# A change to a kernel

A Trainium2 kernel in raw Bass for eight cores. Each change is traced through the code before it is run; then its result is given, and at the end why.

## The inputs

From the reference program:

~~~python
D_MODEL = 1024
BATCH = 8
SEQ = 2048
DEPTH = 1
EPS = 1e-6
MLA_HEADS = 8
MLA_NOPE = 64
MLA_ROPE = 32
MLA_VDIM = 64
MLA_Q_RANK = 384
MLA_KV_RANK = 256
MLA_QK = MLA_NOPE + MLA_ROPE
MLA_WIDTH = MLA_HEADS * MLA_VDIM
ROPE_THETA = 10000.0
Q_BLOCK = 128
GLA_HEADS = 4
GLA_DK = D_MODEL // 2
GLA_DV = D_MODEL
GLA_HK = GLA_DK // GLA_HEADS
GLA_HV = GLA_DV // GLA_HEADS
GLA_GATE_RANK = 16
GLA_GATE_NORM = 16.0
GLA_CHUNK = 64
SPLITS = (MLA_Q_RANK, MLA_KV_RANK, MLA_ROPE, MLA_WIDTH,
          GLA_DK, GLA_DK, GLA_DV, GLA_GATE_RANK, GLA_DV,
          D_MODEL, D_MODEL)
D_IN = sum(SPLITS)
def setup_inputs(seed: int = 0) -> dict:
    key = jax.random.key(seed)
    ks = jax.random.split(key, 20)
    def w(k, shape, fan_in):
        return jax.random.normal(k, shape, jnp.float32) * fan_in ** -0.5
    def gain(k, shape):
        return 1.0 + 0.02 * jax.random.normal(k, shape, jnp.float32)
    x = jax.random.normal(ks[0], (BATCH, SEQ, D_MODEL), jnp.float32)
    positions = (jnp.arange(SEQ, dtype=jnp.int32)[None, :]
                 + jax.random.randint(ks[1], (BATCH, 1), 0, 64, dtype=jnp.int32))
    return {
        'x': x,
        'positions': positions,
        'g_in': gain(ks[2], (DEPTH, D_MODEL)),
        'w_in': w(ks[3], (DEPTH, D_MODEL, D_IN), D_MODEL),
        'g_q': gain(ks[4], (DEPTH, MLA_Q_RANK)),
        'w_uq': w(ks[5], (DEPTH, MLA_Q_RANK, MLA_HEADS * MLA_QK), MLA_Q_RANK),
        'g_kv': gain(ks[6], (DEPTH, MLA_KV_RANK)),
        'w_ukv': w(ks[7], (DEPTH, MLA_KV_RANK, MLA_HEADS * (MLA_NOPE + MLA_VDIM)), MLA_KV_RANK),
        'w_gla_gate': w(ks[8], (DEPTH, GLA_GATE_RANK, GLA_DK), GLA_GATE_RANK),
        'b_gla_gate': 0.01 * jax.random.normal(ks[9], (DEPTH, GLA_DK), jnp.float32),
        'g_gla': gain(ks[10], (DEPTH, GLA_HV)),
        'w_proj_mla': w(ks[11], (DEPTH, MLA_WIDTH, D_MODEL), MLA_WIDTH),
        'w_proj_gla': w(ks[12], (DEPTH, GLA_DV, D_MODEL), GLA_DV),
        'w_out': w(ks[13], (DEPTH, D_MODEL, D_MODEL), D_MODEL),
        'g_final': gain(ks[14], (D_MODEL,)),
    }
~~~

## The kernel

This version passes the check below. Parts that the changes do not touch are left out, as marked.

~~~python
import math
import numpy as np
import concourse.bass as bass
import concourse.mybir as mybir
from concourse.bass_utils import run_bass_kernel_spmd
F32 = mybir.dt.float32
BF16 = mybir.dt.bfloat16
I32 = mybir.dt.int32
AF = mybir.ActivationFunctionType
ALU = mybir.AluOpType
DSZ = {F32: 4, BF16: 2, I32: 4}
S = 2048
D = 1024
NT = 16
NC4 = 4
EPS = 1e-6
DIN = 6320
C_CQ, C_CKV, C_KR, C_ZM, C_QG, C_KG, C_VG, C_ALR, C_ZG, C_GM, C_GG = (
    0, 384, 640, 672, 1184, 1696, 2208, 3232, 3248, 4272, 5296)
NXB = 4
NPT = 3
UNITS = 40
SCALE = 96.0 ** -0.5
TWO_PI = 2 * math.pi
C1 = 6.28125
C2 = TWO_PI - C1
class Arena:
    def __init__(self, nc, nbytes):
        self.t = nc.alloc_sbuf_tensor("arena", [128, nbytes // 4], F32)
        self.nbytes = nbytes
        self.top = 0
        self.views = {F32: self.t}
    def at(self, off, dtype, n):
        sz = DSZ[dtype]
        assert off % 4 == 0 and off + n * sz <= self.nbytes, ("SBUF arena overflow", off, n * sz, self.nbytes)
        if dtype not in self.views:
            self.views[dtype] = self.t.bitcast(dtype)
        return self.views[dtype][:, off // sz: off // sz + n]
    def tile(self, dtype, n, align=64):
        off = (self.top + align - 1) // align * align
        self.top = off + n * DSZ[dtype]
        return self.at(off, dtype, n)
class Banks:
    def __init__(self, nc):
        self.full = [nc.alloc_semaphore(f"bank{b}_full") for b in range(8)]
        self.drained = [nc.alloc_semaphore(f"bank{b}_drained") for b in range(8)]
        self.n_full = [0] * 8
        self.n_drained = [0] * 8
        self.of = {}
    def take(self, key, b, drains=1, fills=1):
        before = self.n_drained[b]
        self.n_full[b] += fills
        self.n_drained[b] += drains
        self.of[key] = (b, self.n_full[b], before, self.n_drained[b])
class Engine:
    def __init__(self, e):
        self.e = e
        self.seen = {}
    def wait_ge(self, sem, value):
        if value > self.seen.get(sem.name, 0):
            self.seen[sem.name] = value
            self.e.wait_ge(sem, value)
BLOCKS = ("qg", "kg", "vg0", "vg1", "zg0", "zg1", "zm", "wpm", "gm0", "gm1", "pg0", "gg0", "pg1", "gg1", "wo0", "wo1")
def r3(ap, a):
    return ap.rearrange("p (a b) -> p a b", a=a)
def k3(dram2d):
    return dram2d.rearrange("(kc p) n -> p kc n", p=128)
PIECES = {"lat": 8, "sm": 8, "X1": 3, "X2": 3, "q": 3, "k": 2, "v": 4, "qg": 8, "kg": 8}
def group(key):
    n = PIECES[key[0]]
    return [("F", key, k) for k in range(n)]
def order_front():
    def quarters(c):
        q0 = group(("lat", c, 0))
        if c > 0:
            q0 += group(("k", 0, c - 1)) + group(("v", 0, c - 1))
        q0 += group(("lat", c, 1)) + [("ones", c, 0)]
        q1 = group(("lat", c, 2)) + [("ones", c, 1)] + group(("lat", c, 3))
        q2 = [("ones", c, 2)] + group(("lat", c, 4)) + [("ones", c, 3)] + group(("sm", c)) + [("ones", c, 4)]
        q3 = group(("q", 0, c)) + group(("X1", c)) + group(("X2", c)) if c < 3 else []
        return [q0, q1, q2, q3]
    beside = {0: [("sin", 1)], 1: [("rtr", 0, 0), ("rtr", 0, 1)],
              2: [("rtr", 1, 0), ("rtr", 1, 1), ("rtr", 2, 0), ("rtr", 2, 1)], 3: [("rtr", 3, 0), ("rtr", 3, 1)]}
    out = [("xs", 0), ("xn", 0), ("xs", 1), ("sin", 0)]
    for t in range(NT):
        if t + 1 < NT:
            out.append(("xn", t + 1))
        out += [("xt", t), ("xc", t)]
        out += quarters(t // 4 - 1)[t % 4] if t >= 4 else beside[t]
        if t + 2 < NT:
            out.append(("xs", t + 2))
    for part in quarters(3):
        out += part
    return out
def attention_units():
    return [(p, c, hh, k) for p in range(4) for c in range(NC4) for hh in range(2) for k in range(2 * c + 2)]
N_QKG = (6, 7, 7, 12)
def order_attention():
    units = attention_units()
    qkg = [(w, l, c) for c in range(NC4) for l in range(4) for w in ("qg", "kg")]
    out = []
    fill, done, cost, total = [], 0, 0.0, 1.0
    def weight(u):
        p, c, hh, k = units[u]
        return 0.6 + 0.6 if k == 2 * c + 1 else 1.0
    ends = [v for v, (p, c, hh, k) in enumerate(units) if k == 2 * c + 1]
    for u in range(len(units) + 5):
        if u < len(units):
            if u % UNITS == 0:
                p = u // UNITS
                groups = []
                if p == 0:
                    groups += [("X1", 3), ("X2", 3), ("q", 0, 3), ("k", 0, 3), ("v", 0, 3)]
                mine = [qkg.pop(0) for _ in range(N_QKG[p])]
                if p + 1 < 4:
                    for c in range(NC4):
                        groups += [("q", p + 1, c), mine.pop(0), ("k", p + 1, c), ("v", p + 1, c)]
                groups += mine
                out += fill[done:]
                fill, done, cost = [f for g in groups for f in group(g)], 0, 0.0
                total = sum(weight(v) for v in range(u, u + UNITS))
            out.append(("S", u))
        if u - 3 in ends:
            out.append(("rcp", ends.index(u - 3)))
        if 2 <= u < len(units) + 2:
            out.append(("PV", u - 2))
        if u - 4 in ends:
            out.append(("scale", ends.index(u - 4)))
        if u < len(units):
            cost += weight(u)
            until = min(len(fill), int(math.ceil(len(fill) * cost / total)))
            out += fill[done:until]
            done = until
    return out
def order_gates():
    chains = [(c, l) for c in range(NC4) for l in range(4)]
    out = []
    for i in range(2 * NT):
        out.append(("vg", i // 2, i % 2))
        if i % 2 == 0:
            j = i // 2
            out += [("gate",) + chains[j], ("gexp",) + chains[j], ("gln",) + chains[j], ("scan",) + chains[j]]
            if j > 0:
                out += [("gexps",) + chains[j - 1], ("gmul",) + chains[j - 1]]
    out += [("gexps",) + chains[-1], ("gmul",) + chains[-1]]
    return out
def order_gla():
    zg = [("zg", m, c) for c in range(NC4) for m in range(8)]
# ... lines 149 to 152 left out
    for i in range(2 * NT + 3):
        if done < len(groups):
            out.append(groups[done])
            done += 1
        if i + 1 < 2 * NT - 2:
            out.append(("kst", i + 1))
        if i < 2 * NT:
            out.append(("st0", i))
        if 0 <= i - 1 < 2 * NT:
            out.append(("st1", i - 1))
        if 0 <= i - 2 < 2 * NT:
            out.append(("st2a", i - 2))
        if 0 <= i - 3 < 2 * NT:
            out.append(("st2b", i - 3))
    return out + groups[done:]
def order_merge():
    return [(which, m, c) for which in ("ym", "yg") for m in range(8) for c in range(NC4)]
def build_program():
    nc = bass.Bass("TRN2", target_bir_lowering=False)
    def din(name, shape, dt=F32):
        return nc.dram_tensor(name, shape, dt, kind="ExternalInput").ap()
# ... lines 174 to 178 left out
    wsm_d = din("w_small", [128, 8 * 128])
    wblk_d = din("w_blocks", [len(BLOCKS) * 128, 4096])
    gq_d = din("g_q", [128, 3])
    wuq_d = din("w_uq", [128, 3 * 768])
    gkv_d = din("g_kv", [128, 2])
    wukv_d = din("w_ukv", [128, 2 * 1024])
    wgg_d = din("w_gla_gate", [16, 512])
    bgg_d = din("b_gla_gate", [128, 4])
    ggla_d = din("g_gla", [128, 2])
    gfin_d = din("g_final", [1, D])
    out_d = nc.dram_tensor("out", [S, D], F32, kind="ExternalOutput").ap()
    A = Arena(nc, 212736)
    psum = nc.alloc_psum_tensor("psum", [128, 4096], F32)
    psum_b = psum.bitcast(BF16)
    B = Banks(nc)
    def bank(i):
        return psum[:, i * 512:(i + 1) * 512]
    def bank2(i):
        return r3(psum[:, i * 512:(i + 2) * 512], 2)
    def bank_b(i):
        return psum_b[:, i * 1024:(i + 1) * 1024]
    hT = r3(A.tile(BF16, 8 * S), 8)
    slots = [A.tile(BF16, 4096) for _ in range(4)]
    off_oT = (A.top + 63) // 64 * 64
    oT = r3(A.tile(BF16, 4 * S), 4)
    junk = A.tile(BF16, D)
    ident_b = A.tile(BF16, 128)
    ident_f = A.tile(F32, 128)
    ones_b = A.tile(BF16, 128)
    maskb = A.tile(BF16, 128)
    mask01 = A.tile(BF16, 128)
    eps_t = A.tile(F32, 1)
    half_t = A.tile(F32, 1)
    mhalf = A.tile(F32, 2)
    lnq_t = A.tile(F32, 1)
    sign_t = A.tile(F32, 1)
    gq_t = A.tile(F32, 3)
    gkv_t = A.tile(F32, 2)
    ggl_t = A.tile(F32, 2)
    nbg_t = A.tile(F32, 4)
    dec = r3(A.tile(F32, 4 * NT), 4)
    posi = A.tile(I32, NT)
    posf = A.tile(F32, NT)
    freqrow = A.tile(F32, 16)
    st0 = A.tile(F32, 3 * NT)
    ss4 = [A.tile(F32, 6) for _ in range(2)]
    iota_i = junk.bitcast(I32)[:, 0:128]
    base = (A.top + 63) // 64 * 64
    o_Q, o_V, o_PT, o_rc, o_K = 0, 16384, 28672, 34816, 38912
    o_cq, o_ckv, o_QR, o_wuq, o_wukv, o_qg, o_kg, o_end = 55296, 67584, 75776, 83968, 88576, 92672, 109056, 125440
    assert base + o_end <= A.nbytes, (base + o_end, A.nbytes)
    def at(off, dtype, n):
        return A.at(base + off, dtype, n)
    Qall = r3(at(o_Q, BF16, 4 * S), 4)
    alr = at(o_Q, F32, S)[96:128, :]
    wga = at(o_Q + 8192, F32, 512)[96:128, :]
    V = [r3(at(o_V + 6144 * i, BF16, NT * 192), NT) for i in range(2)]
    PT = [r3(at(o_PT + 2048 * i, BF16, 1024), 2) for i in range(NPT)]
    rc = [at(o_rc + 2048 * i, F32, 512) for i in range(2)]
    Kall = r3(at(o_K, BF16, 4 * S), 4)
    cqT = r3(at(o_cq, BF16, 3 * S), 3)
    ckvT = r3(at(o_ckv, BF16, 2 * S), 2)
    QR = [at(o_QR + 4096 * i, BF16, S) for i in range(2)]
    wuq = r3(at(o_wuq, BF16, 3 * 768), 3)
    wukv = r3(at(o_wukv, BF16, 2 * 1024), 2)
    qgT = r3(at(o_qg, BF16, 4 * S), 4)
    kgT = r3(at(o_kg, BF16, 4 * S), 4)
    cosT = A.at(off_oT, F32, S)
    sinT = A.at(off_oT + 8192, F32, S)
    rep = [at(o_Q + 8192, F32, S), at(o_K + 8192, F32, S)]
    ang = [at(o_QR + 2048 * i, F32, 512) for i in range(4)]
    ang_i = [at(o_QR + 2048 * i, I32, 512) for i in range(4)]
    sq = [at(o_V + 6144 + 1024 * i, BF16, 512) for i in range(4)]
    rtmp = [at(o_V + 10240 + 2048 * i, F32, 512) for i in range(4)]
    krope = at(o_rc, BF16, S)
    krt = [slots[i].bitcast(F32)[:, 1536:2048] for i in range(2)]
    xs = [at(o_qg + 4096 * i, F32, D) for i in range(NXB)]
    xn = [at(o_kg + 2048 * i, BF16, D) for i in range(2)]
    gin_bc = at(o_kg + 4096, F32, D)
    ropet = [at(o_kg + 8192 + 2048 * i, F32, 512) for i in range(4)]
    gA = [at(o_K + 2048 * i, F32, 512) for i in range(2)]
    gB = [at(o_K + 4096 + 2048 * i, F32, 512) for i in range(2)]
    gC = [at(o_K + 8192 + 2048 * i, F32, 512) for i in range(2)]
# ... lines 262 to 264 left out
    zu = [at(o_K + 1024 * i, BF16, 512) for i in range(3)]
    vg = r3(at(o_cq, BF16, NT * 1024), NT)
    Sbf = [[r3(at(o_wukv + 2048 * p + 1024 * i, BF16, 512), 2) for i in range(2)] for p in range(2)]
    zgT = r3(at(0, BF16, 8 * S), 8)
    Sst = [r3(at(32768 + 2048 * p, F32, 512), 2) for p in range(2)]
    AmT = [r3(at(36864 + 512 * i, BF16, 256), 2) for i in range(2)]
    kstT = [r3(at(37888 + 512 * i, BF16, 256), 2) for i in range(2)]
    ogn = [junk[:, 512 * i:512 * (i + 1)] for i in range(2)]
    mT = r3(at(o_qg, BF16, 8 * S), 8)
    woutb = r3(at(o_K, BF16, 8 * D), 2)
    yt = [at(32768 + 2048 * i, F32, 512) for i in range(2)]
    yu = [at(36864 + 1024 * i, BF16, 512) for i in range(2)]
    xf = [at(o_cq + 4096 * i, F32, D) for i in range(NXB)]
    oout = [at(o_cq + 16384 + 4096 * i, F32, D) for i in range(2)]
    gfin_bc = at(o_cq + 24576, F32, D)
    slots.append(at(o_cq + 28672, BF16, 4096))
    fst = st0
    UN = attention_units()
    FRONT, ATTN, GATES, GLA, MERGE = order_front(), order_attention(), order_gates(), order_gla(), order_merge()
    NU = len(UN)
    ENDS = [u for u, (p, c, hh, k) in enumerate(UN) if k == 2 * c + 1]
    def unit_n0(u):
        p, c, hh, k = UN[u]
        return 256 if k == 2 * c + 1 else 0
    def block_of(u):
        p, c, hh, k = UN[u]
        return (p * NC4 + c) * 2 + hh
    def block_ends(u):
        p, c, hh, k = UN[u]
        return k == 2 * c + 1
    n_misc = 0
    for st in FRONT + ATTN:
        if st[0] == "xt":
            B.take(st, 2)
        elif st[0] == "rtr":
            B.take(st, n_misc % 2)
            n_misc += 1
        elif st[0] == "ones" and st[2] in (0, 3):
            B.take(("norm",) + (st[1], (2, 4)[st[2] // 3]), n_misc % 2)
            n_misc += 1
        elif st[0] == "F" and st[2] == 0:
            if st[1][0] == "lat":
                B.take(st[1], 3 + st[1][2])
            else:
                B.take(st[1], n_misc % 2)
                n_misc += 1
        elif st[0] == "S":
            B.take(st, 2 + 2 * (st[1] % 2))
        elif st[0] == "PV" and block_ends(st[1]):
            n = block_of(st[1])
            B.take(("O", n), 6 + n % 2, fills=0)
    evac = {}
    for st in GATES:
        if st[0] == "vg":
            B.take(st, len(evac) % 3)
            evac[st] = ("dve", "act")[len(evac) % 2]
        elif st[0] == "gate":
            B.take(st, 3 + (st[1] * 4 + st[2]) % 4)
    n_z = 0
    for st in GLA:
        if st[0] in ("zg", "zm"):
# ... lines 326 to 337 left out
    for n, st in enumerate(MERGE):
# ... lines 339 to 343 left out
    sem = nc.alloc_semaphore
# ... lines 345 to 349 left out
    W = {}
    def load(name, slot, after, kcn=8):
        n_loads[slot] += 1
        i = BLOCKS.index(name)
        W[name] = (slot, n_loads[slot], r3(slots[slot], kcn), slots[slot], wblk_d[i * 128:(i + 1) * 128, :], after)
    load("qg", 2, None)
# ... lines 356 to 359 left out
    load("zg1", 3, ("kg", 3, 3))
    load("zm", 0, ("vg", NT - 1, 0))
    load("wpm", 1, ("vg", NT - 1, 1), 4)
    load("gm0", 2, ("zg", 3, 3))
    load("gm1", 3, ("zg", 7, 3))
    load("pg0", 4, None)
    load("gg0", 0, ("zm", 3, 3))
    load("pg1", 1, ("y", "ym", 7, 3))
    load("gg1", 2, ("g", "ym", 3, 3))
    wcq = [r3(slots[0][:, 1024 * j:1024 * (j + 1)], 8) for j in range(3)]
    wckv = r3(slots[1][:, 0:2048], 8)
    wsm = r3(slots[1][:, 2048:3072], 8)
    g_const, v_const, g_vones, g_gcon = sem("g_const"), sem("v_const"), sem("g_vones"), sem("g_gcon")
    d_xs = [sem(f"d_xs{i}") for i in range(NXB)]
    d_gin, d_pos, d_small = sem("d_gin"), sem("d_pos"), sem("d_small")
    a_xss, g_xms, g_xrs, v_xn = sem("a_xss"), sem("g_xms"), sem("g_xrs"), sem("v_xn")
    v_ang, a_sin = sem("v_ang"), sem("a_sin")
    a_sq, p_ones, a_lln, a_lrs = sem("a_sq"), sem("p_ones"), sem("a_lln"), sem("a_lrs")
    v_w = sem("v_w")
    v_kr1, v_kr, v_qr = sem("v_kr1"), sem("v_kr"), sem("v_qr")
    d_k0 = [sem(f"d_k0_{c}") for c in range(NC4)]
    d_q0 = [sem(f"d_q0_{c}") for c in range(NC4)]
    d_k1 = sem("d_k1")
    d_q = [None] + [sem(f"d_q{p}") for p in range(1, 4)]
    p_pv, a_rln, a_rc = sem("p_pv"), sem("a_rln"), sem("a_rc")
    d_wga, d_gla = sem("d_wga"), sem("d_gla")
    a_gexp, a_gln, v_scan, a_dec, a_gB, a_gC = (
        sem("a_gexp"), sem("a_gln"), sem("v_scan"), sem("a_dec"), sem("a_gB"), sem("a_gC"))
    v_qmul, v_kmul = sem("v_qmul"), sem("v_kmul")
    v_kst, a_sbf, a_oss, g_oms, g_ors = sem("v_kst"), sem("a_sbf"), sem("a_oss"), sem("g_oms"), sem("g_ors")
    v_zm, g_wg, v_yu, v_mT = sem("v_zm"), sem("g_wg"), sem("v_yu"), sem("v_mT")
    d_gfin = sem("d_gfin")
    d_wout = [sem("d_wout0"), sem("d_wout1")]
    d_xf = [sem(f"d_xf{i}") for i in range(NXB)]
    a_fss, a_fln, a_frs, v_oo = sem("a_fss"), sem("a_fln"), sem("a_frs"), sem("v_oo")
    d_out = [sem("d_out0"), sem("d_out1")]
    def full(key):
        b, n, _, _ = B.of[key]
        return B.full[b], n
    def drained(key):
        b, _, _, after = B.of[key]
        return B.drained[b], after
    LAST_O = [("O", 30), ("O", 31)]
    LAST_OT = ("ot", 2 * NT - 1)
    def sp_program(engine):
        e = Engine(engine)
        def load_x(t):
            engine.dma_start(out=xs[t % NXB], in_=x_d[t * 128:(t + 1) * 128, :]).then_inc(d_xs[t % NXB], 16)
        engine.dma_start(out=posi, in_=pos_d).then_inc(d_pos, 16)
        load_x(0)
        engine.dma_start(out=gin_bc, in_=gin_d.to_broadcast([128, D])).then_inc(d_gin, 16)
        for t in range(1, NXB):
            load_x(t)
        engine.dma_start(out=gq_t, in_=gq_d).then_inc(d_small, 16)
        engine.dma_start(out=gkv_t, in_=gkv_d).then_inc(d_small, 16)
# ... lines 415 to 417 left out
        for c in range(NC4):
            sl = slice(c * 512, (c + 1) * 512)
            e.wait_ge(v_kr, c + 1)
            for hf in range(2):
                engine.dma_start(out=Kall[64 + 16 * hf:80 + 16 * hf, 0:2, sl], in_=krope[32 * hf:32 * hf + 16, sl].unsqueeze(1).to_broadcast([16, 2, 512])).then_inc(d_k0[c], 16)
            if c < 3:
                e.wait_ge(v_qr, 2 * c + 2)
                for h in range(2):
                    for hf in range(2):
                        engine.dma_start(out=Qall[64 + 16 * hf:80 + 16 * hf, h, sl], in_=QR[hf][16 * h:16 * h + 16, sl]).then_inc(d_q0[c], 16)
        e.wait_ge(*full(("rtr", 3, 0)))
        e.wait_ge(*full(("rtr", 3, 1)))
        for hf in range(2):
            engine.dma_start(out=Kall[64 + 16 * hf:80 + 16 * hf, 2:4, :], in_=krope[32 * hf:32 * hf + 16, :].unsqueeze(1).to_broadcast([16, 2, S])).then_inc(d_k1, 16)
        e.wait_ge(v_qr, 8)
        sl = slice(3 * 512, 4 * 512)
        for h in range(2):
            for hf in range(2):
                engine.dma_start(out=Qall[64 + 16 * hf:80 + 16 * hf, h, sl], in_=QR[hf][16 * h:16 * h + 16, sl]).then_inc(d_q0[3], 16)
        e.wait_ge(g_gcon, 1)
        engine.dma_start(out=wga[16:32, :], in_=wgg_d).then_inc(d_wga, 16)
        engine.dma_start(out=nbg_t, in_=bgg_d).then_inc(d_gla, 16)
        engine.dma_start(out=ggl_t, in_=ggla_d).then_inc(d_gla, 16)
        for p in range(1, 4):
            if p >= 2:
                e.wait_ge(p_pv, UNITS * (p - 1))
            for h in range(2 * p, 2 * p + 2):
                for hf in range(2):
                    engine.dma_start(out=Qall[64 + 16 * hf:80 + 16 * hf, h % 4, :], in_=QR[hf][16 * h:16 * h + 16, :]).then_inc(d_q[p], 16)
        e.wait_ge(*drained(LAST_OT))
        engine.dma_start(out=gfin_bc, in_=gfin_d.to_broadcast([128, D])).then_inc(d_gfin, 16)
        for t in range(NXB):
            engine.dma_start(out=xf[t], in_=x_d[t * 128:(t + 1) * 128, :]).then_inc(d_xf[t], 16)
# ... lines 451 to 463 left out
    def pool_program(engine):
        e = Engine(engine)
        TT = engine.tensor_tensor
        def load_slot(name):
            slot, _, _, dst, src, after = W[name]
            if after is not None:
                e.wait_ge(*full(after))
            engine.dma_start(out=dst, in_=src).then_inc(d_slot[slot], 16)
        engine.iota(iota_i, [[1, 128]], base=0, channel_multiplier=-1).then_inc(g_const, 1)
        for j in range(16):
            fj = float(np.float32(10000.0) ** np.float32(-j / 16.0))
# ... lines 475 to 485 left out
        for st in FRONT:
# ... lines 487 to 495 left out
            elif st[0] == "xs":
# ... lines 497 to 500 left out
                e.wait_ge(g_xms, t + 1)
                TT(out=rs, in0=ms, in1=mhalf[:, 0:1], op=ALU.pow).then_inc(g_xrs, 1)
        e.wait_ge(v_kr, 4)
        e.wait_ge(*full(("norm", 3, 4)))
# ... lines 505 to 515 left out
        engine.tensor_scalar(out=nbg_t, in0=nbg_t, scalar1=-1.0, scalar2=None, op0=ALU.mult).then_inc(g_gcon, 1)
        load_slot("zg0")
        load_slot("zg1")
        e.wait_ge(p_pv, NU)
        engine.memset(rmask, 1.0).then_inc(g_gcon, 1)
        e.wait_ge(g_gcon, 3)
# ... lines 522 to 524 left out
        for u in range(2 * NT):
# ... lines 526 to 530 left out
            e.wait_ge(g_oms, u + 1)
            TT(out=ss[:, 4:6], in0=ss[:, 2:4], in1=mhalf[:, 0:2], op=ALU.pow).then_inc(g_ors, 1)
        load_slot("gm1")
        e.wait_ge(*drained(LAST_OT))
        load_slot("pg0")
        load_slot("gg0")
        def gains(name):
            slot, n, w = W[name][0:3]
            e.wait_ge(d_slot[slot], 16 * n)
            for par in range(2):
                half = w.rearrange("p (k two) n -> p k two n", two=2)[:, :, par, :]
                engine.tensor_scalar(out=half, in0=half, scalar1=ggl_t[:, par:par + 1], scalar2=None, op0=ALU.mult).then_inc(g_wg, 1)
# ... lines 543 to 550 left out
    def pe_program(engine):
        e = Engine(engine)
        def bank_free(key):
            b, _, before, _ = B.of[key]
            e.wait_ge(B.drained[b], before)
            return b
        def evacuated(key):
            e.wait_ge(*drained(key))
        def weights(name):
            slot, n, w = W[name][0:3]
            e.wait_ge(d_slot[slot], 16 * n)
            return w
        def last_of(key, mm):
            mm.then_inc(full(key)[0], 1)
        def hT_ready(c):
            for t in range(4 * c, 4 * c + 4):
                evacuated(("xt", t))
# ... lines 568 to 624 left out
        for st in FRONT:
            if st[0] == "rtr":
                _, g, idx = st
                e.wait_ge(v_const, 2)
                e.wait_ge(a_sin, 2 * (g // 2) + idx + 1)
                b = bank_free(st)
# ... lines 631 to 634 left out
            elif st[0] == "xt":
# ... lines 636 to 638 left out
                for kc in range(8):
                    mm = engine.transpose(out=bank_b(b)[:, kc * 128:(kc + 1) * 128], in_=xn[t % 2][:, kc * 128:(kc + 1) * 128], identity=ident_b)
                last_of(st, mm)
            elif st[0] == "F":
# ... lines 643 to 653 left out
                mm.then_inc(B.full[b] if j in (2, 4) else p_ones, 1)
        for st in ATTN:
            if st[0] == "S":
                u = st[1]
                p, c, hh, k2 = UN[u]
                i = (2 * p + hh) % 4
                b = bank_free(st)
                if u < 2:
                    for j in range(3):
                        evacuated(("lat", 3, j))
                evacuated(("q", p, c))
                if p == 0:
                    e.wait_ge(d_q0[c], 64)
                else:
                    e.wait_ge(d_q[p], 64)
                for m in range(2):
                    kt = 2 * k2 + m
                    j = kt - 4 * c
                    n0 = 128 * j if j > 0 else 0
                    evacuated(("k", p, kt // 4))
                    if p == 0:
                        e.wait_ge(d_k0[kt // 4], 32)
                    else:
                        e.wait_ge(d_k1, 32)
                    mm = engine.matmul(bank(b + m)[:, n0:512], lhsT=Kall[0:96, i, kt * 128:(kt + 1) * 128], rhs=Qall[0:96, i, c * 512 + n0:(c + 1) * 512], start=True, stop=(j < 0))
                    if j >= 0:
                        mm = engine.matmul(bank(b + m)[:, n0:n0 + 128], lhsT=ident_b, rhs=maskb, start=False, stop=True)
                last_of(st, mm)
            elif st[0] == "PV":
                u = st[1]
                p, c, hh, k2 = UN[u]
                n = block_of(u)
                evacuated(("S", u))
                e.wait_ge(g_vones, 1 if p % 2 == 0 else 2)
                b = B.of["O", n][0]
                if k2 == 0:
                    bank_free(("O", n))
                for m in range(2):
                    kt = 2 * k2 + m
                    j = kt - 4 * c
                    n0 = 128 * j if j > 0 else 0
                    evacuated(("v", p, kt // 4))
                    mm = engine.matmul(bank(b)[:, n0:512], lhsT=V[p % 2][:, kt, 64 * hh:64 * hh + 128], rhs=PT[u % NPT][:, m, n0:512], start=(kt == 0), stop=(kt == 4 * c + 3))
                mm.then_inc(p_pv, 1)
            elif st[0] == "F":
                piece(st[1], st[2])
        for st in GATES:
            if st[0] == "vg":
                _, t, hp = st
                w = weights(("vg0", "vg1")[hp])
                b = bank_free(st)
                for kc in range(8):
                    mm = engine.matmul(bank(b), lhsT=hT[:, kc, t * 128:(t + 1) * 128], rhs=w[:, kc, :], start=(kc == 0), stop=(kc == 7))
                last_of(st, mm)
            elif st[0] == "gate":
                _, c, l = st
                e.wait_ge(d_wga, 16)
                evacuated(("sm", c))
                b = bank_free(st)
                last_of(st, engine.matmul(bank(b), lhsT=wga[:, l * 128:(l + 1) * 128], rhs=alr[:, c * 512:(c + 1) * 512], start=True, stop=True))
        for st in GLA:
            if st[0] in ("zg", "zm"):
# ... lines 716 to 767 left out
        for st in MERGE:
# ... lines 769 to 797 left out
    def act_program(engine):
        e = Engine(engine)
        def filled(key):
            e.wait_ge(*full(key))
            return B.of[key][0]
        def evacuated(key):
            e.wait_ge(*drained(key))
        e.wait_ge(v_const, 4)
        e.wait_ge(g_const, 23)
        n_sq = 0
        for st in FRONT:
# ... lines 809 to 835 left out
            elif st[0] == "ones" and st[2] in (2, 4):
                _, c, j = st
                b = filled(("norm", c, j))
                i = 0 if j == 2 else 2
                engine.activation(out=rtmp[i], in_=bank(b), func=AF.Ln, scale=1.0 / (384.0 if j == 2 else 256.0), bias=eps_t).then_inc(B.drained[b], 1)
                evacuated(("norm", c, j))
                if c > 0:
                    for jj in range(3) if j == 2 else range(3, 5):
                        evacuated(("lat", c - 1, jj))
                engine.activation(out=rtmp[i + 1], in_=rtmp[i], func=AF.Exp, scale=-0.5).then_inc(a_lrs, 1)
            elif st[0] == "F" and st[1][0] == "q" and st[2] == 2:
                _, p, c = st[1]
# ... lines 848 to 858 left out
        for st in ATTN:
            if st[0] == "S":
# ... lines 861 to 863 left out
                if u >= NPT:
                    e.wait_ge(p_pv, u - NPT + 1)
                elif u == 0:
                    for j in range(5):
                        evacuated(("lat", 3, j))
                engine.activation(out=PT[u % NPT][:, :, n0:512], in_=bank2(b)[:, :, n0:512], func=AF.Exp, scale=SCALE).then_inc(B.drained[b], 1)
            elif st[0] == "rcp":
                n_o = st[1]
# ... lines 872 to 879 left out
                if n_o >= 2:
                    evacuated(("O", n_o - 2))
                e.wait_ge(p_pv, u + 1)
                engine.activation(out=rc[k][slo:slo + 64, :], in_=bank(b)[slo:slo + 64, :], func=AF.Ln).then_inc(a_rln, 1)
                e.wait_ge(a_rln, n_o + 1)
                engine.activation(out=rc[k][slo:slo + 64, :], in_=rc[k][slo:slo + 64, :], func=AF.Exp, scale=-1.0).then_inc(a_rc, 1)
        e.wait_ge(p_pv, NU)
        e.wait_ge(g_gcon, 2)
        for st in GATES:
# ... lines 889 to 892 left out
            elif st[0] == "gexp":
# ... lines 894 to 896 left out
                if j >= 2:
                    e.wait_ge(a_gC, j - 1)
                engine.activation(out=gA[j % 2], in_=bank(b), func=AF.Exp, scale=-1.0, bias=nbg_t[:, l:l + 1]).then_inc(B.drained[b], 1)
            elif st[0] == "gln":
                _, c, l = st
                j = 4 * c + l
                evacuated(("gate", c, l))
                if j >= 2:
                    e.wait_ge(v_qmul, j - 1)
                engine.activation(out=gB[j % 2], in_=gA[j % 2], func=AF.Ln, bias=1.0, scale=1.0).then_inc(a_gln, 1)
            elif st[0] == "gexps":
                _, c, l = st
                j = 4 * c + l
                e.wait_ge(v_scan, j + 1)
                engine.activation(out=dec[:, l, 4 * c:4 * c + 4], in_=r3(gA[j % 2], 4)[:, :, 127], func=AF.Exp, scale=-1.0 / 16).then_inc(a_dec, 1)
                engine.activation(out=gB[j % 2], in_=gA[j % 2], func=AF.Exp, scale=-1.0 / 16, bias=lnq_t).then_inc(a_gB, 1)
                if j >= 2:
                    e.wait_ge(v_kmul, j - 1)
                engine.activation(out=gC[j % 2], in_=gA[j % 2], func=AF.Exp, scale=1.0 / 16).then_inc(a_gC, 1)
        n_zm = 0
        for st in GLA:
# ... lines 918 to 950 left out
        for n, st in enumerate(MERGE):
            b = filled(("g",) + st)
            engine.activation(out=yt[n % 2], in_=bank(b), func=AF.Tanh, scale=0.5).then_inc(B.drained[b], 1)
        for t in range(NT):
            ss, ln, rs = (fst[:, 3 * t + k:3 * t + k + 1] for k in range(3))
            evacuated(("f", t, 0))
            eps = eps_t
            if t == NT - 1:
                engine.activation(out=junk[:, 0:512], in_=xf[t % NXB][:, 0:512], func=AF.Square, accum_out=ss).then_inc(a_fss, 1)
                e.wait_ge(a_fss, t + 1)
                eps = half_t
                engine.activation(out=eps, in_=ss, func=AF.Identity, scale=1.0 / D, bias=eps_t).then_inc(a_fln, 1)
                evacuated(("f", t, 1))
                e.wait_ge(a_fln, t + 1)
                engine.activation(out=junk[:, 512:1024], in_=xf[t % NXB][:, 512:1024], func=AF.Square, accum_out=ss).then_inc(a_fss, 1)
            else:
                evacuated(("f", t, 1))
                engine.activation(out=junk, in_=xf[t % NXB], func=AF.Square, accum_out=ss).then_inc(a_fss, 1)
            last = t // (NT - 1)
            e.wait_ge(a_fss, t + 1 + last)
            engine.activation(out=ln, in_=ss, func=AF.Ln, scale=1.0 / D, bias=eps).then_inc(a_fln, 1)
            e.wait_ge(a_fln, t + 1 + last)
            engine.activation(out=rs, in_=ln, func=AF.Exp, scale=-0.5).then_inc(a_frs, 1)
    def dve_program(engine):
        e = Engine(engine)
        def filled(key):
            e.wait_ge(*full(key))
            return B.of[key][0]
        def evacuated(key):
            e.wait_ge(*drained(key))
        TT, TS, STT, CP = engine.tensor_tensor, engine.tensor_scalar, engine.scalar_tensor_tensor, engine.tensor_copy
        e.wait_ge(g_const, 1)
        TS(out=ident_f, in0=iota_i, scalar1=0, scalar2=None, op0=ALU.is_equal).then_inc(v_const, 1)
        e.wait_ge(v_const, 1)
        CP(out=ident_b, in_=ident_f).then_inc(v_const, 1)
        TS(out=maskb, in0=iota_i, scalar1=0, scalar2=-30000.0, op0=ALU.is_lt, op1=ALU.mult).then_inc(v_const, 1)
        TS(out=mask01, in0=iota_i, scalar1=0, scalar2=None, op0=ALU.is_ge).then_inc(v_const, 1)
        e.wait_ge(g_const, 17)
        e.wait_ge(d_pos, 16)
        CP(out=posf, in_=posi).then_inc(v_ang, 1)
        e.wait_ge(v_ang, 1)
        TT(out=r3(ang[0][:, 0:256], NT), in0=posf.unsqueeze(2).to_broadcast([128, NT, 16]), in1=freqrow.unsqueeze(1).to_broadcast([128, NT, 16]), op=ALU.mult).then_inc(v_ang, 1)
        e.wait_ge(v_ang, 2)
        TS(out=ang[0][:, 256:512], in0=ang[0][:, 0:256], scalar1=math.pi / 2, scalar2=None, op0=ALU.add).then_inc(v_ang, 1)
        e.wait_ge(v_ang, 3)
        TS(out=ang_i[2], in0=ang[0], scalar1=1.0 / TWO_PI, scalar2=None, op0=ALU.mult).then_inc(v_ang, 1)
        e.wait_ge(v_ang, 4)
        CP(out=ang[3], in_=ang_i[2]).then_inc(v_ang, 1)
        e.wait_ge(v_ang, 5)
        STT(out=ang[1], in0=ang[3], scalar=-C1, in1=ang[0], op0=ALU.mult, op1=ALU.add).then_inc(v_ang, 1)
        e.wait_ge(v_ang, 6)
        STT(out=ang[0], in0=ang[3], scalar=-C2, in1=ang[1], op0=ALU.mult, op1=ALU.add).then_inc(v_ang, 1)
        e.wait_ge(v_ang, 7)
        TS(out=ang[2], in0=ang[0], scalar1=math.pi, scalar2=-TWO_PI, op0=ALU.is_gt, op1=ALU.mult)
        TS(out=ang[3], in0=ang[0], scalar1=-math.pi, scalar2=TWO_PI, op0=ALU.is_lt, op1=ALU.mult).then_inc(v_ang, 1)
        e.wait_ge(v_ang, 8)
        TT(out=ang[1], in0=ang[0], in1=ang[2], op=ALU.add).then_inc(v_ang, 1)
        e.wait_ge(v_ang, 9)
        TT(out=ang[0], in0=ang[1], in1=ang[3], op=ALU.add).then_inc(v_ang, 1)
        e.wait_ge(v_ang, 10)
        TS(out=ang[1], in0=ang[0], scalar1=math.pi, scalar2=-math.pi, op0=ALU.min, op1=ALU.max).then_inc(v_ang, 1)
        def piece_done(key):
            kind = key[0]
            if kind == "X2":
                c = key[1]
                sl = slice(c * 512, (c + 1) * 512)
                for idx in range(2):
                    evacuated(("rtr", c, idx))
                if c > 0:
                    e.wait_ge(v_qr, 2 * c)
                b = filled(("X1", c))
                TT(out=ropet[0], in0=bank(b), in1=cosT[:, sl], op=ALU.mult)
                TT(out=ropet[3], in0=bank(b), in1=sinT[:, sl], op=ALU.mult).then_inc(B.drained[b], 1)
                b = filled(("X2", c))
                TT(out=ropet[1], in0=bank(b), in1=sinT[:, sl], op=ALU.mult)
                TT(out=ropet[2], in0=bank(b), in1=cosT[:, sl], op=ALU.mult).then_inc(B.drained[b], 1)
                evacuated(("X1", c))
                evacuated(("X2", c))
                TT(out=QR[0][:, sl], in0=ropet[0], in1=ropet[1], op=ALU.subtract).then_inc(v_qr, 1)
                TT(out=QR[1][:, sl], in0=ropet[2], in1=ropet[3], op=ALU.add).then_inc(v_qr, 1)
            elif kind in ("q", "k"):
                _, p, c = key
                sl = slice(c * 512, (c + 1) * 512)
                if p >= 2:
                    e.wait_ge(p_pv, UNITS * (p - 1))
                dst = Qall if kind == "q" else Kall
                i = 2 * (p % 2)
                b = filled(key)
                CP(out=dst[0:64, i, sl], in_=bank(b)[0:64, :])
                CP(out=dst[0:64, i + 1, sl], in_=bank(b)[64:128, :]).then_inc(B.drained[b], 1)
            elif kind == "v":
                _, p, c = key
                e.wait_ge(g_vones, 1 + p % 2)
                if p >= 2:
                    e.wait_ge(p_pv, UNITS * (p - 1))
                b = filled(key)
                dst = V[p % 2][:, 4 * c:4 * c + 4, :].rearrange("p t (s e) -> p t s e", s=3)[:, :, 0:3:2, :]
                CP(out=dst, in_=bank(b).rearrange("p (t s e) -> p t s e", t=4, s=2)).then_inc(B.drained[b], 1)
            elif kind in ("qg", "kg"):
                _, l, c = key
                b = filled(key)
                dst = qgT if kind == "qg" else kgT
                CP(out=dst[:, l, c * 512:(c + 1) * 512], in_=bank(b)).then_inc(B.drained[b], 1)
        for st in FRONT:
# ... lines 1055 to 1058 left out
            elif st[0] == "xn":
# ... lines 1060 to 1065 left out
                STT(out=xn[t % 2], in0=xs[t % NXB], scalar=rs, in1=gin_bc, op0=ALU.mult, op1=ALU.mult).then_inc(v_xn, 1)
            elif st[0] == "ones" and st[2] in (2, 4):
                _, c, j = st
                if (c, j) == (0, 2):
                    e.wait_ge(d_small, 32)
                    e.wait_ge(d_wuq, 16)
                    for k in range(3):
                        TS(out=wuq[:, k, :], in0=wuq[:, k, :], scalar1=gq_t[:, k:k + 1], scalar2=None, op0=ALU.mult).then_inc(v_w, 1)
                    e.wait_ge(d_wukv, 16)
                    for k in range(2):
                        TS(out=wukv[:, k, :], in0=wukv[:, k, :], scalar1=gkv_t[:, k:k + 1], scalar2=None, op0=ALU.mult).then_inc(v_w, 1)
                e.wait_ge(a_lrs, 2 * c + (1 if j == 2 else 2))
                for jj in range(3) if j == 2 else range(3, 5):
                    dst = (cqT[:, jj, :] if jj < 3 else ckvT[:, jj - 3, :])[:, c * 512:(c + 1) * 512]
                    b = filled(("lat", c, jj))
                    TT(out=dst, in0=bank(b), in1=rtmp[1 if j == 2 else 3], op=ALU.mult).then_inc(B.drained[b], 1)
            elif st[0] == "F" and st[2] == PIECES[st[1][0]] - 1:
                key = st[1]
                if key[0] in ("lat", "q", "v"):
                    pass
                elif key[0] == "sm":
                    c = key[1]
                    sl = slice(c * 512, (c + 1) * 512)
                    b = filled(key)
                    if c > 0:
                        e.wait_ge(v_kr, c)
                    for idx in range(2):
                        evacuated(("rtr", c, idx))
                    CP(out=alr[:, sl], in_=bank(b)[0:32, :])
                    TT(out=krt[0][0:48, :], in0=bank(b)[0:48, :], in1=cosT[0:48, sl], op=ALU.mult).then_inc(v_kr1, 1)
                    TT(out=krt[1][0:48, :], in0=bank(b)[64:112, :], in1=sinT[64:112, sl], op=ALU.mult).then_inc(B.drained[b], 1)
                    e.wait_ge(v_kr1, c + 1)
                    evacuated(key)
                    STT(out=krope[0:48, sl], in0=krt[1][0:48, :], scalar=sign_t[0:48, :], in1=krt[0][0:48, :], op0=ALU.mult, op1=ALU.add).then_inc(v_kr, 1)
                else:
                    piece_done(key)
        for st in ATTN:
            if st[0] == "scale":
                n_o = st[1]
                p, c, hh, k2 = UN[ENDS[n_o]]
                vlo, slo = (0, 64) if hh == 0 else (64, 0)
                b = B.of["O", n_o][0]
                e.wait_ge(a_rc, n_o + 1)
                TT(out=oT[vlo:vlo + 64, p, c * 512:(c + 1) * 512], in0=bank(b)[vlo:vlo + 64, :], in1=rc[n_o % 2][slo:slo + 64, :], op=ALU.mult).then_inc(B.drained[b], 1)
            elif st[0] == "F" and st[2] == PIECES[st[1][0]] - 1:
                piece_done(st[1])
        e.wait_ge(g_gcon, 4)
        for st in GATES:
            if st[0] == "vg" and evac[st] == "dve":
                _, t, hp = st
                b = filled(st)
                CP(out=vg[:, t, hp * 512:(hp + 1) * 512], in_=bank(b)).then_inc(B.drained[b], 1)
            elif st[0] == "scan":
                _, c, l = st
                j = 4 * c + l
                e.wait_ge(a_gln, j + 1)
                engine.tensor_tensor_scan(out=gA[j % 2], data0=rmask, data1=gB[j % 2], initial=0.0, op0=ALU.mult, op1=ALU.add).then_inc(v_scan, 1)
            elif st[0] == "gmul":
                _, c, l = st
                j = 4 * c + l
                sl = slice(c * 512, (c + 1) * 512)
                e.wait_ge(a_gB, j + 1)
                evacuated(("qg", l, c))
                TT(out=qgT[:, l, sl], in0=qgT[:, l, sl], in1=gB[j % 2], op=ALU.mult).then_inc(v_qmul, 1)
                e.wait_ge(a_gC, j + 1)
                evacuated(("kg", l, c))
                TT(out=kgT[:, l, sl], in0=kgT[:, l, sl], in1=gC[j % 2], op=ALU.mult).then_inc(v_kmul, 1)
        n_zm = 0
        for st in GLA:
            if st[0] == "zm":
                _, m, c = st
                evacuated(st)
                sl = oT[:, m, c * 512:(c + 1) * 512]
                TT(out=sl, in0=sl, in1=zu[n_zm % 3], op=ALU.mult).then_inc(v_zm, 1)
                n_zm += 1
            elif st[0] == "kst":
# ... lines 1142 to 1146 left out
                if u >= 2:
                    filled(("kt", u - 2))
                TT(out=kstT[u % 2], in0=kgT[:, 2 * p:2 * p + 2, tb], in1=dec[:, 2 * p:2 * p + 2, t:t + 1].to_broadcast([128, 2, 128]), op=ALU.mult).then_inc(v_kst, 1)
            elif st[0] == "st0":
                u = st[1]
                b = filled(("A", u))
                if u >= 2:
                    filled(("o", u - 2))
                TT(out=AmT[u % 2], in0=r3(bank(b)[:, 0:256], 2), in1=mask01.unsqueeze(1).to_broadcast([128, 2, 128]), op=ALU.mult).then_inc(B.drained[b], 1)
            elif st[0] == "st1":
                u = st[1]
# ... lines 1158 to 1170 left out
            elif st[0] == "st2a":
# ... lines 1172 to 1174 left out
                if u >= 2:
                    filled(("ot", u - 2))
                TT(out=r3(ogn[u % 2], 2), in0=r3(bank(b), 2), in1=ss4[u % 2][:, 4:6].unsqueeze(2).to_broadcast([128, 2, 256]), op=ALU.mult).then_inc(B.drained[b], 1)
            elif st[0] == "st2b":
                u = st[1]
# ... lines 1180 to 1184 left out
                zsl = zgT[:, 4 * p:4 * p + 4, tb]
                TT(out=zsl, in0=r3(bank_b(b)[:, 0:512], 4), in1=zsl, op=ALU.mult).then_inc(B.drained[b], 1)
        for n, st in enumerate(MERGE):
            which, m, c = st
# ... lines 1189 to 1193 left out
            else:
                STT(out=yu[n % 2], in0=yt[n % 2], scalar=1.0, in1=bank(b), op0=ALU.add, op1=ALU.mult).then_inc(B.drained[b], 1)
                evacuated(("y",) + st)
                evacuated(("y", "ym", m, c))
                TT(out=mT[:, m, sl], in0=mT[:, m, sl], in1=yu[n % 2], op=ALU.add).then_inc(v_mT, 1)
        e.wait_ge(d_gfin, 16)
        for t in range(NT + 1):
# ... lines 1201 to 1220 left out
_NC_CACHE = {}
# ... lines 1222 to 1237 left out
    def rows(w):
        k, n = w.shape
        return np.ascontiguousarray(w.reshape(k // 128, 128, n).transpose(1, 0, 2).reshape(128, k // 128 * n))
# ... lines 1241 to 1268 left out
~~~

## The check

Each version is built for the chip and then run in the instruction-level simulator with its race detector on. The run must end, and the outputs must be finite and agree with the reference within bounds. A version can fail by a data race, a semaphore race, a deadlock, NaN or inf, wrong values, a read of memory that it has not written, or a refusal by the build. The simulator fills memory that was never written with NaN and refuses most reads of bytes that still belong to an earlier tile. The race detector takes semaphore waits and drains, with what follows from them, as order. Queue order serves between TensorE's matmuls and transposes, except in the row-tile case below; on another engine it does not order a compute instruction's write after an earlier compute instruction's read, whatever the distance. It also counts as data races, when nothing orders them, two engines on one PSUM bank and 32-partition quadrant, reads included; two matmuls from different row tiles of one tiling mode into one bank and quadrant; and two Pool instructions in which different Q7 cores both read or both write the same 16 partitions, the cores being counted from each operand's start partition. A wait on an engine's compute instruction covers its earlier compute instructions. Most reads of SBUF or PSUM bytes last written under another tensor's name are refused, padding included.

## Change 1, to the kernel above

~~~diff
--- before.py
+++ after.py
@@ -120,6 +120,8 @@
                 fill, done, cost = [f for g in groups for f in group(g)], 0, 0.0
                 total = sum(weight(v) for v in range(u, u + UNITS))
             out.append(("S", u))
+        if 2 <= u < len(units) + 2 and units[u - 2][3] >= 2 * units[u - 2][1]:
+            out.append(("mask", u - 2))
         if u - 3 in ends:
             out.append(("rcp", ends.index(u - 3)))
         if 2 <= u < len(units) + 2:
@@ -205,7 +207,7 @@
     ident_b = A.tile(BF16, 128)
     ident_f = A.tile(F32, 128)
     ones_b = A.tile(BF16, 128)
-    maskb = A.tile(BF16, 128)
+    keepb = A.tile(BF16, 128)
     mask01 = A.tile(BF16, 128)
     eps_t = A.tile(F32, 1)
     half_t = A.tile(F32, 1)
@@ -234,6 +236,7 @@
     wga = at(o_Q + 8192, F32, 512)[96:128, :]
     V = [r3(at(o_V + 6144 * i, BF16, NT * 192), NT) for i in range(2)]
     PT = [r3(at(o_PT + 2048 * i, BF16, 1024), 2) for i in range(NPT)]
+    PTd = [{n0: r3(at(o_PT + 2048 * i + 2 * n0, BF16, 1280), 2)[:, :, 0:128] for n0 in (0, 256)} for i in range(NPT)]
     rc = [at(o_rc + 2048 * i, F32, 512) for i in range(2)]
     Kall = r3(at(o_K, BF16, 4 * S), 4)
     cqT = r3(at(o_cq, BF16, 3 * S), 3)
@@ -286,6 +289,10 @@
     def unit_n0(u):
         p, c, hh, k = UN[u]
         return 256 if k == 2 * c + 1 else 0
+    def on_diagonal(u):
+        p, c, hh, k = UN[u]
+        return k >= 2 * c
+    MASKS = [u for u in range(NU) if on_diagonal(u)]
     def block_of(u):
         p, c, hh, k = UN[u]
         return (p * NC4 + c) * 2 + hh
@@ -381,7 +388,7 @@
     d_q0 = [sem(f"d_q0_{c}") for c in range(NC4)]
     d_k1 = sem("d_k1")
     d_q = [None] + [sem(f"d_q{p}") for p in range(1, 4)]
-    p_pv, a_rln, a_rc = sem("p_pv"), sem("a_rln"), sem("a_rc")
+    p_pv, v_mask, a_rln, a_rc = sem("p_pv"), sem("v_mask"), sem("a_rln"), sem("a_rc")
     d_wga, d_gla = sem("d_wga"), sem("d_gla")
     a_gexp, a_gln, v_scan, a_dec, a_gB, a_gC = (
         sem("a_gexp"), sem("a_gln"), sem("v_scan"), sem("a_dec"), sem("a_gB"), sem("a_gC"))
@@ -675,15 +682,16 @@
                         e.wait_ge(d_k0[kt // 4], 32)
                     else:
                         e.wait_ge(d_k1, 32)
-                    mm = engine.matmul(bank(b + m)[:, n0:512], lhsT=Kall[0:96, i, kt * 128:(kt + 1) * 128], rhs=Qall[0:96, i, c * 512 + n0:(c + 1) * 512], start=True, stop=(j < 0))
-                    if j >= 0:
-                        mm = engine.matmul(bank(b + m)[:, n0:n0 + 128], lhsT=ident_b, rhs=maskb, start=False, stop=True)
+                    mm = engine.matmul(bank(b + m)[:, n0:512], lhsT=Kall[0:96, i, kt * 128:(kt + 1) * 128], rhs=Qall[0:96, i, c * 512 + n0:(c + 1) * 512], start=True, stop=True)
                 last_of(st, mm)
             elif st[0] == "PV":
                 u = st[1]
                 p, c, hh, k2 = UN[u]
                 n = block_of(u)
-                evacuated(("S", u))
+                if on_diagonal(u):
+                    e.wait_ge(v_mask, MASKS.index(u) + 1)
+                else:
+                    evacuated(("S", u))
                 e.wait_ge(g_vones, 1 if p % 2 == 0 else 2)
                 b = B.of["O", n][0]
                 if k2 == 0:
@@ -983,7 +991,7 @@
         TS(out=ident_f, in0=iota_i, scalar1=0, scalar2=None, op0=ALU.is_equal).then_inc(v_const, 1)
         e.wait_ge(v_const, 1)
         CP(out=ident_b, in_=ident_f).then_inc(v_const, 1)
-        TS(out=maskb, in0=iota_i, scalar1=0, scalar2=-30000.0, op0=ALU.is_lt, op1=ALU.mult).then_inc(v_const, 1)
+        TS(out=keepb, in0=iota_i, scalar1=0, scalar2=3e38, op0=ALU.is_ge, op1=ALU.mult).then_inc(v_const, 1)
         TS(out=mask01, in0=iota_i, scalar1=0, scalar2=None, op0=ALU.is_ge).then_inc(v_const, 1)
         e.wait_ge(g_const, 17)
         e.wait_ge(d_pos, 16)
@@ -1100,7 +1108,11 @@
                 else:
                     piece_done(key)
         for st in ATTN:
-            if st[0] == "scale":
+            if st[0] == "mask":
+                u = st[1]
+                evacuated(("S", u))
+                TT(out=PTd[u % NPT][unit_n0(u)], in0=PTd[u % NPT][unit_n0(u)], in1=keepb.unsqueeze(1).to_broadcast([128, 2, 128]), op=ALU.min).then_inc(v_mask, 1)
+            elif st[0] == "scale":
                 n_o = st[1]
                 p, c, hh, k2 = UN[ENDS[n_o]]
                 vlo, slo = (0, 64) if hh == 0 else (64, 0)
~~~

### Trace

1. The hunks, in order.
 - `order_attention`: adds ("mask", u-2) entries ahead of rcp and PV for units with k >= 2c.
 - Constants: `maskb` becomes `keepb`, same size.
 - `PTd`: new views into the PT bytes, for n0 of 0 and 256.
 - `on_diagonal`, `MASKS`: host-side helpers.
 - `v_mask`: new semaphore.
 - PE "S": the identity/mask matmul goes, and the score matmul now has stop=True.
 - PE "PV": diagonal units wait on `v_mask` instead of the bank's drained count.
 - DVE constants: `keepb` is 3e38 or 0.
 - DVE ATTN: new in-place min on `PTd`.

2. Does `PTd` hit the right columns? `r3(at(..., 1280), 2)` gives two rows of 640 elements, sliced to 128. For n0=0 it covers elements 0..127 and 640..767. PT has 512 per m, so 640 is m=1, column 128. At k=2c, m=0 has j=0 (columns 0:128) and m=1 has j=1 (128:256), a match. For n0=256 it covers m=0 columns 256:384 and 256+640=896, which is m=1 column 384, matching j=2 and j=3. The base view for i=2 runs 1024 bytes past PT into rc, but the slice ends at element 1023, inside PT.

3. Are the values right? `iota` with channel_multiplier=-1 is column minus partition, query minus key. The removed mask put -30000 where that is below 0; `keepb` is 3e38 where it is at least 0 and 0 elsewhere. 3e38 fits bf16. min(exp, 3e38) keeps the value and min(exp, 0) gives 0. The V ones columns sum the same PT, so the denominators agree.

4. Is the min a legal DVE instruction? Both inputs are bf16 SBUF starting at partition 0, shape [128,2,128]; `keepb` is broadcast with step 0 as `mask01` is in "st0". Output and in0 are the identical pattern. Both SBUF inputs start in one quadrant, so the hazard the Trainium skill's VectorE page gives for different quadrants does not arise.

5. Are the PT accesses ordered? Exp u writes PT[u%3] and increments the bank's drained semaphore. The mask runs `evacuated(("S", u))` first, then increments `v_mask`. PV u waits `MASKS.index(u) + 1`. Exp u+3 waits `p_pv` at u+1, so it follows PV u and through it the mask. `keepb` reaches the mask through `v_const` 4 on ACT, exp, then drained. Each link is a semaphore wait.

6. Which waits vanished? PE dropped `evacuated(("S", u))` on diagonal units. The next S on that bank still calls `bank_free`, and `v_mask` implies exp finished. With the accumulating matmul gone, start=True, stop=True completes each group. Exp still reads m=1 columns its matmul does not write, but neither PV nor `PTd` uses those.

7. Do other loops mishandle the new tuple? The bank loop tests `st[0]` before `st[2]`, so a two-element ("mask", u) short-circuits. PE falls through S, PV and F; ACT's printed branches are S and rcp. Mask entries come in increasing u, so the `MASKS.index` counts match.

8. Can the new PE-on-DVE dependence close a cycle? Previously PV needed only ACT's exp for PT. Now PV u on a diagonal needs a DVE instruction queued in step u+2. Any DVE instruction queued earlier that waits for that PV would block it. The candidates are in `piece_done`: for q, k and v, `if p >= 2: e.wait_ge(p_pv, UNITS * (p - 1))`. For p=2 the value is 40, meaning PV of units 0..39.

9. Where do those pieces sit? At u=40, u % UNITS == 0 and the pair is 1. Groups begin ("q", 2, 0), one qkg group, ("k", 2, 0), ("v", 2, 0), repeated for four c. Pieces per c: 3+8+2+4=17, so 68; the remaining 7-4=3 qkg groups add 24, total 92. The weights: each pair has 8 block ends at 1.2 and 32 others at 1.0, so total is 41.6. Unit 40 is (1,0,0,0), not an end, cost 1.0. `until` = ceil(92*1/41.6) = ceil(2.21) = 3. Step 40 therefore emits all three pieces of ("q", 2, 0).

10. The queues at that point. Step 40 emits S 40, mask 38, PV 38, then the pieces ("F", ("q",2,0), 0..2). On DVE the third piece has st[2] == 2 == PIECES["q"]-1, so `piece_done` runs there and waits `p_pv` >= 40. PV 39 comes in step 41, right after mask 39.

11. Is unit 39 a masked one? Unit 39 is (0,3,1,7): k=7 >= 6, so yes. Pair 0 holds 8 blocks with 2 diagonal units each, so `MASKS.index(39)` is 15 and PE waits `v_mask` >= 16. Mask 39 is the sixteenth increment, and it lies on the DVE queue behind the wait for `p_pv` >= 40. VectorE's queue is strict FIFO by the Trainium skill's PSUM page, so it cannot overtake.

12. Could `p_pv` reach 40 otherwise? The only printed increment is `mm.then_inc(p_pv, 1)`, one per PV in order; after PV 38 it is 39. PE stops at PV 39 with `v_mask` at 15. ACT can finish exp 39 and exp 40, but raises neither semaphore. DVE has not waited on `p_pv` at 40 before, as window 0 pieces have p <= 1, so the wait is really emitted. The cycle is closed: DVE waits for PV 39, PV 39 for mask 39, mask 39 for DVE.

13. Could something stop earlier? In window 0, u=0..39, the `piece_done` calls have p <= 1 and no `p_pv` wait. Masks 0..38 each follow only waits already satisfiable in list order, since pieces depend on earlier PE entries. Partly left-out functions such as `piece` do not affect the cycle, whose three waits are all printed.

14. Weighing: the view, values, legality and data ordering hold. The cycle at step 40 is certain on every schedule, because it depends only on queue order and counts. It is expected that the run will stop with DVE waiting on `p_pv` 40 and PE on `v_mask` 16.

Verdict before the run: it deadlocks (chance of passing: 3 in 100).

### Result

The version deadlocked.

~~~text
DeadlockException: Deadlock detected!
simulate(): machine quiescent with 5 timeline(s) still parked — deadlock:
  Core 0: PE waits for DVE, DVE waits for PE.
  Core 0: PE is stuck at I-975 (EventSemaphore, just before kernel.py:704): v_mask (Sem166) is 15 and must be >= 16. DVE I-6804 (TensorTensor, kernel.py:1114) would add 1, but comes 5 instructions after I-6799, where DVE is stuck; 48 more instructions would add to it.
  Core 0: DVE is stuck at I-6799 (EventSemaphore, just before kernel.py:1047): p_pv (Sem165) is 39 and must be >= 40. PE I-977 (Matmult, kernel.py:704) would add 1, but comes 2 instructions after I-975, where PE is stuck; 120 more instructions would add to it.
  Core 0: SP is stuck at I-8470 (EventSemaphore, just before kernel.py:453): p_pv (Sem165) is 39 and must be >= 40. PE I-977 (Matmult, kernel.py:704) would add 1, but comes 2 instructions after I-975, where PE is stuck; 120 more instructions would add to it.
  Core 0: ACT is stuck at I-5117 (EventSemaphore, just before kernel.py:877): bank2_full (Sem102) is 37 and must be >= 38. PE I-983 (Matmult, kernel.py:685) would add 1, but comes 8 instructions after I-975, where PE is stuck; 130 more instructions would add to it.
  Core 0: PL is stuck at I-8231 (EventSemaphore, just before kernel.py:478): bank0_full (Sem100) is 30 and must be >= 54. PE I-1016 (Matmult, kernel.py:613) would add 1, but comes 41 instructions after I-975, where PE is stuck; 98 more instructions would add to it.
~~~

## Trying a fix

Steps 8 to 12 found it: DVE at kernel.py:1047 wants `p_pv` 40 and has 39, while PE at kernel.py:704 wants `v_mask` 16 and has 15. Mask 39 must precede the fill pieces of step 40, and mask 79 likewise those of step 80.

~~~diff
--- before.py
+++ after.py
@@ -121,6 +121,6 @@
                 total = sum(weight(v) for v in range(u, u + UNITS))
             out.append(("S", u))
-        if 2 <= u < len(units) + 2 and units[u - 2][3] >= 2 * units[u - 2][1]:
-            out.append(("mask", u - 2))
+        if 1 <= u < len(units) + 1 and units[u - 1][3] >= 2 * units[u - 1][1]:
+            out.append(("mask", u - 1))
         if u - 3 in ends:
             out.append(("rcp", ends.index(u - 3)))
~~~

Masks 39 and 79 now precede the pieces of steps 40 and 80 that wait for `p_pv` 40 and 80, so PV 39 and PV 79 can run. Each mask needs only its exp, which stands a step earlier in the list. Mask order and counts stay the same. The earlier wait on ACT closes no visible cycle; the left-out lines and a data fault hidden by the deadlock are the remaining risk. Chance of passing: 92 in 100.

The patched version passed the check.

The run confirms that with each mask one step earlier the simulator finishes, with values in bounds and no race reported; the version was not run on a chip. The patch cures the fault by queue order and adds no wait. Where unit u-1 is on the diagonal, DVE now waits for its exp before the pieces of step u. The same line serves mask 79; that place was not tested alone.

## Why change 1 failed

The rule: on an in-order queue, an instruction that another engine's progress needs must stand ahead of any wait which only that progress can end. It follows from the code's counts and the Trainium skill's strict FIFO for VectorE. Before the change PV 39 waited only for ACT's exp where P was concerned, so DVE could stand at its wait while PE went on. Both waits are real semaphore waits, so a chip would hang too (not run).

The trace in hindsight. The forecast was right, and steps 9 to 12 decided it. Those steps hold: the total weight of 41.6, the 92 pieces and the sixteenth place in `MASKS` recount correctly. The pass of the patched version, which keeps the `PTd` views, `keepb`, the min and the dropped PE wait, bears out steps 2 to 6 in the simulator. Step 13 leaned on `piece`, whose definition is left out whole and not, as the step says, in part; the message shows PE reaching PV 39, so that doubt is closed.

To carry over. When work between two engines moves onto an in-order queue, check that each new instruction is queued ahead of any wait on that queue which needs its result, above all where a new window of fill work begins.
